# A change to a kernel

A Trainium2 kernel in Tile for eight cores. Each change is traced through the code before it is run; then its result is given, and at the end why.

## The inputs

From the reference program:

~~~python
D_MODEL = 1024
BATCH = 1
SEQ = 512
DEPTH = 1
CONV_A_WIDTH = 512
CONV_A_K = 3
DN_HEADS = 8
DN_DK = 128
DN_DV = 128
DN_CONV_K = 5
CHUNK = 64
DN_QK = DN_HEADS * DN_DK
DN_VW = DN_HEADS * DN_DV
N_BRANCH = 2
D_FF = 2816
N_MOD = 9
EPS = 1e-6
SPLIT_SIZES = (
    CONV_A_WIDTH,
    CONV_A_WIDTH,
    CONV_A_WIDTH,
    2 * DN_QK + DN_VW,
    DN_VW,
    4 * DN_HEADS,
    N_BRANCH * D_MODEL,
)
IN_COLS = sum(SPLIT_SIZES)
SPLIT_OFFSETS = tuple(int(v) for v in np.cumsum(SPLIT_SIZES)[:-1])
kernel_name = "bidir_hybrid_conv_gdn_macaron_adaln"
_drawn_inputs = setup_float32
def setup_float32(seed: int = 0) -> dict:
    key = jax.random.key(0)
    ks = jax.random.split(key, 24)
    L = DEPTH
    f32 = jnp.float32
    def nrm(k, shape, fan_in):
        return jax.random.normal(k, shape, f32) * (fan_in ** -0.5)
    def gain(k, shape):
        return 1.0 + 0.02 * jax.random.normal(k, shape, f32)
    def a_log(k):
        return jnp.log(jax.random.uniform(k, (L, DN_HEADS), f32, minval=1.0, maxval=16.0))
    def dt_bias(k):
        dt = jnp.exp(jax.random.uniform(k, (L, DN_HEADS), f32,
                                        minval=math.log(1e-3), maxval=math.log(1e-1)))
        return dt + jnp.log(-jnp.expm1(-dt))
    return {
        "x": jax.random.normal(ks[0], (BATCH, SEQ, D_MODEL), f32),
        "c": jax.random.normal(ks[1], (BATCH, D_MODEL), f32),
        "w_ada": nrm(ks[2], (L, D_MODEL, N_MOD * D_MODEL), D_MODEL),
        "b_ada": 0.02 * jax.random.normal(ks[3], (L, N_MOD * D_MODEL), f32),
        "norm_ffn1": gain(ks[4], (L, D_MODEL)),
        "w_ffn1_up": nrm(ks[5], (L, D_MODEL, 2 * D_FF), D_MODEL),
        "w_ffn1_down": nrm(ks[6], (L, D_FF, D_MODEL), D_FF),
        "norm_mix": gain(ks[7], (L, D_MODEL)),
        "w_in": nrm(ks[8], (L, D_MODEL, IN_COLS), D_MODEL),
        "conv_a": nrm(ks[9], (L, CONV_A_K, CONV_A_WIDTH), CONV_A_K),
        "conv_dn": nrm(ks[10], (L, DN_CONV_K, 2 * DN_QK + DN_VW), DN_CONV_K),
        "a_log_fwd": a_log(ks[11]),
        "dt_bias_fwd": dt_bias(ks[12]),
        "a_log_bwd": a_log(ks[13]),
        "dt_bias_bwd": dt_bias(ks[14]),
        "dn_norm": gain(ks[15], (L, DN_DV)),
        "w_a_out": nrm(ks[16], (L, CONV_A_WIDTH, D_MODEL), CONV_A_WIDTH),
        "w_b_out": nrm(ks[17], (L, DN_VW, D_MODEL), DN_VW),
        "w_out": nrm(ks[18], (L, D_MODEL, D_MODEL), D_MODEL),
        "norm_ffn2": gain(ks[19], (L, D_MODEL)),
        "w_ffn2_up": nrm(ks[20], (L, D_MODEL, 2 * D_FF), D_MODEL),
        "w_ffn2_down": nrm(ks[21], (L, D_FF, D_MODEL), D_FF),
        "norm_final": gain(ks[22], (D_MODEL,)),
    }
def setup_float32(seed=0):
    import zlib
    import numpy as np
    out = dict(_drawn_inputs(seed))
    spreads = {}
    factors = {'norm_ffn1': 5.49,
     'norm_mix': 2.816,
     'a_log_bwd': 2.843,
     'dn_norm': 45.808,
     'norm_ffn2': 22.89,
     'norm_final': 7.839}
    for name, (base, spread) in spreads.items():
        noise = np.random.default_rng([zlib.crc32(name.encode()), seed]).standard_normal(out[name].shape)
        drawn = base * np.exp(spread * noise) if base else spread * noise
        out[name] = __import__('jax').numpy.asarray(drawn.astype(out[name].dtype))
    for name, factor in factors.items():
        out[name] = (out[name] * factor).astype(out[name].dtype)
    return out
def setup_inputs():
    return {k: jnp.asarray(v).astype(jnp.bfloat16) for k, v in setup_float32(0).items()}
~~~

## The kernel

This version passes the check below. Parts that the changes do not touch are left out, as marked.

~~~python
import numpy as np
import ml_dtypes
import concourse.bass as bass
from concourse import mybir
BF = mybir.dt.bfloat16
F32 = mybir.dt.float32
AF = mybir.ActivationFunctionType
OP = mybir.AluOpType
GROUPS = [list(range(8))]
EPS = 1e-6
T = [34, 30]
N = [272, 240]
OFF = [0, 272]
TOFF = [0, 34]
HID = [(0, 128), (128, 128), (256, 96)]
def input_shard_spec():
    ax = ("core_a", "core_b", "hbm")
    return {k: (None, ax) for k in ("a_log_fwd", "a_log_bwd", "dt_bias_fwd", "dt_bias_bwd")}
def bcast(ap, axis, n):
    a = ap.unsqueeze(axis)
    shape = list(a.shape)
    shape[axis] = n
    return a.broadcast_to(shape)
def level_masks():
    r = np.arange(128)[:, None]
    c = np.arange(128)[None, :]
    m = np.zeros((128, 7, 2, 128), np.float32)
    for l in range(7):
        s = 1 << l
        same = (r // (2 * s)) == (c // (2 * s))
        up = same & ((r // s) % 2 == 0) & ((c // s) % 2 == 1)
        m[:, l, 0, :] = -up.astype(np.float32)
        m[:, l, 1, :] = -up.T.astype(np.float32)
    return m.reshape(128, 7 * 256).astype(ml_dtypes.bfloat16)
def kernel(tc, ins, outs):
    nc = tc.nc
    ET = mybir.EngineType
    with tc.manual_schedule(engines={ET.PE, ET.Activation, ET.DVE, ET.SP}):
        build(tc, ins, outs)
def build(tc, ins, outs):
    nc = tc.nc
    out = outs[0]
    V, S, G, PE = nc.vector, nc.scalar, nc.gpsimd, nc.tensor
# ... lines 44 to 58 left out
    with tc.sbuf_pool(name="sb", bufs=1) as sb, tc.sbuf_pool(name="wk", bufs=2) as wk, tc.psum_pool(name="pp", bufs=1) as pp:
        def psum(name, tag="ps"):
            return pp.tile([128, 512], F32, name=name, tag=tag, bufs=6 if tag == "ps" else 2)
        def psum16(name, tag="ps"):
            return pp.tile([128, 1024], BF, name=name, tag=tag, bufs=6 if tag == "ps" else 2)
        def st(shape, dt, name, tag=None):
            return sb.tile(shape, dt, name=name) if tag is None else sb.tile(shape, dt, name=name, tag=tag)
        def tmp(name, w=272, p=128):
            return wk.tile([p, w], F32, name=name, tag="f32a", bufs=8)
        def kp(ap):
            return ap.rearrange("(k p) c -> p k c", p=128)
        def ld(out_, in_):
            nc.sync.dma_start(out=out_, in_=in_)
        silu_set = lambda: S.preload_act_table_set("silu_and_others")
        ln_set = lambda: S.preload_act_table_set("natural_log_exp_and_others")
        def gather(src, dst, stream, pat):
            with tc.collective(replica_groups=GROUPS, shared_outs=[dst], sems=1, stream=stream) as cc:
                inc = cc.remote_dma_broadcast_einops(dst, src, remote_sem=cc.sems[0], repeat=pat)
                cc.wait_inc(cc.sems[0], inc, acquire=[dst])
        def a2a(src, dst, stream):
            with tc.collective(replica_groups=GROUPS, shared_outs=[dst], sems=1, stream=stream) as cc:
                inc = cc.remote_dma_broadcast_einops(dst, src, remote_sem=cc.sems[0], rearrange="R p S f -> S p R f")
                cc.wait_inc(cc.sems[0], inc, acquire=[dst])
        silu_set()
        cT = st([128, 8], BF, "cT")
        S.dma_start(out=cT[:], in_=ins["c"][0].rearrange("(p k) -> p k", p=128))
# ... lines 85 to 98 left out
        def load_nw(i, ap):
            ld(nw[:, i, :], ap.rearrange("(b p) -> p b", p=128))
# ... lines 101 to 103 left out
        def up_piece(t, src, k0, k1):
            v = kp(src)
            for j in range(2):
                ld(t[:, k0:k1, j, :], v[:, k0:k1, bass.ds(pid * 352 + 2816 * j, 352)])
        def load_dn(t, src):
            ld(t[:, 0:2, :], src[bass.ds(pid * 352, 256), :].rearrange("(m p) c -> p m c", p=128))
            ld(t[:96, 2, :], src[bass.ds(pid * 352 + 256, 96), :])
        def const_tile(val, name):
            t = st([128, 128], BF, name)
            G.memset(t[:], val)
            return t
# ... lines 115 to 118 left out
        ones_v = const_tile(1.0 / 128, "ones_v")
        ones_q = const_tile(1.0, "ones_q")
        ones_e = const_tile(128 * EPS, "ones_e")
        cact = st([128, 8], BF, "cact")
        S.activation(cact[:], cT[:], AF.Silu)
        ln_set()
        def matvec(w, nblk, bias, name):
            ps = psum("ps_" + name)
            for j in range(nblk):
                for k in range(8):
                    PE.matmul(ps[:, j:j + 1], lhsT=w[:, k, j * 128:(j + 1) * 128], rhs=cact[:, k:k + 1], start=(k == 0), stop=(k == 7))
            loc = st([128, nblk], F32, name + "_l")
            V.tensor_tensor(loc[:], ps[:, :nblk], bias[:], OP.add)
            full = st([128, 8, nblk], F32, name)
            gather(loc[:], full[:], name, "R p f -> S p R f")
            return full[:].rearrange("p r j -> p (r j)")
        ss = st([128, 4], F32, "ss")
        rs = st([128, 4], F32, "rs")
        u1 = [st([128, 8, N[h]], BF, f"u1_{h}", f"u13{h}") for h in range(2)]
        xn = st([128, 4, 1024], BF, "xn", "R4")
        pxa = [psum16(f"pxa{t}") for t in range(3)]
        pxb = [psum16(f"pxb{t}", "acc") for t in range(2)]
        wps = psum("wps")
        def warm(n):
            for _ in range(n):
                PE.matmul(wps[:], lhsT=ones_q[:], rhs=bcast(ones_q[:], 1, 4), start=True, stop=True)
        def xdst(b, h):
            if h == 0:
                return pxa[b // 3][:, (b % 3) * 272:(b % 3) * 272 + 272]
            return pxb[b // 4][:, (b % 4) * 240:(b % 4) * 240 + 240]
        def x_ss(t):
            if t % 2 == 0:
                S.activation(xn[:, t, :], xt[:, t, :], AF.Square, accum_out=ss[:, t:t + 1])
            else:
                V.scalar_tensor_tensor(xn[:, t, :], xt[:, t, :], 1.0, xt[:, t, :], OP.mult, OP.mult, accum_out=ss[:, t:t + 1])
        def x_rs(t):
            S.activation(rs[:, t:t + 1], ss[:, t:t + 1], AF.Ln, bias=epst[:, 0:1], scale=1.0 / 1024)
            S.activation(rs[:, t:t + 1], rs[:, t:t + 1], AF.Exp, scale=-0.5)
        def x_tr(t):
            V.tensor_scalar(xn[:, t, :], xt[:, t, :], rs[:, t:t + 1], None, OP.mult)
            for b in range(8):
                xb = xn[:, t, b * 128:(b + 1) * 128]
                if t < 2:
                    PE.transpose(xdst(b, 0)[:, t * 128:(t + 1) * 128], xb, ident[:])
                elif t == 2:
                    PE.transpose(xdst(b, 0)[:, 256:272], xb, ident[:, 0:16])
                else:
                    PE.transpose(xdst(b, 1)[:, 112:240], xb, ident[:])
        def x_tr2b():
            for b in range(8):
                PE.transpose(xdst(b, 1)[:, 0:112], xn[:, 2, b * 128:(b + 1) * 128], ident[:, 16:128])
# ... lines 170 to 173 left out
        ada2 = st([128, 8, 384], BF, "ada2")
        ld(ada2[:], wada[:, :, bass.ds(pid * 384 + 2048, 384)])
        bad2 = st([128, 3], BF, "bad2")
# ... lines 177 to 191 left out
        load_nw(1, ins["norm_mix"][0])
        warm(8)
        x_ss(0)
        x_rs(0)
        x_ss(1)
        x_tr(0)
        x_rs(1)
        x_ss(2)
        x_tr(1)
        x_rs(2)
        x_ss(3)
        x_tr(2)
        A1 = st([128, 8], F32, "A1")
        V.scalar_tensor_tensor(A1[:], m1[:, 8:16], 1.0, nw[:, 0, :], OP.add, OP.mult)
        sh1 = m1[:, 0:8]
        def u1_evac(h):
            for b in range(8):
                src = xdst(b, h)
                dst = u1[h][:, b, :]
                if b in (1, 4, 6):
                    S.activation(dst, src, AF.Identity, bias=sh1[:, b:b + 1], scale=A1[:, b:b + 1])
                else:
                    V.tensor_scalar(dst, src, A1[:, b:b + 1], sh1[:, b:b + 1], OP.mult, OP.add)
        u1_evac(0)
        x_rs(3)
        class Ffn:
            def __init__(f, name, rhs, wup, wd):
                f.name, f.rhs, f.wup, f.wd = name, rhs, wup, wd
                f.hT = [st([128, 3, N[h]], BF, f"{name}_hT{h}", f"hT{h}") for h in range(2)]
                f.bank = {}
            def mm(f, h, m, j, k):
                n = N[h]
                o, w = HID[m]
                p = f.bank[h, m, j]
                r = f.rhs(h, k)
                o_ = p[:w, :n] if len(r.shape) == 2 else p[:w, :n].rearrange("p (r t) -> p r t", r=8)
                PE.matmul(o_, lhsT=f.wup[:, k, j, o:o + w], rhs=r, start=(k == 0), stop=(k == 7))
            def alloc(f, h, m, tag="ps"):
                for j in range(2):
                    f.bank[h, m, j] = psum(f"{f.name}u{j}", tag)
            def act(f, h, m):
                n, w = N[h], HID[m][1]
                s1 = tmp("fs1")
                S.activation(s1[:w, :n], f.bank[h, m, 0][:w, :n], AF.Silu)
                V.tensor_tensor(f.hT[h][:w, m, :], s1[:w, :n], f.bank[h, m, 1][:w, :n], OP.mult)
            def up(f, h, m, tag="ps"):
                f.alloc(h, m, tag)
                for j in range(2):
                    for k in range(8):
                        f.mm(h, m, j, k)
                f.act(h, m)
            def up_k(f, h, hook, hook0):
                for m in range(3):
                    f.alloc(h, m)
                for k0 in (0, 4):
                    if k0 == 4:
                        hook0()
                    for m in range(3):
                        for j in range(2):
                            for k in range(k0, k0 + 4):
                                f.mm(h, m, j, k)
                        if k0 == 4 and m == 1:
                            hook()
                            f.act(h, 0)
                            f.act(h, 1)
                f.act(h, 2)
            def down_init(f, h):
                f.part = st([128, 8, 8 * T[h]], BF, f"{f.name}_part{h}", f"u13{h}")
                return f.part
            def down(f, h, b, gain):
                n, t = N[h], T[h]
                p = psum(f"{f.name}d")
                for m, (o, w) in enumerate(HID):
                    PE.matmul(p[:, :n], lhsT=f.wd[:w, m, b * 128:(b + 1) * 128], rhs=f.hT[h][:w, m, :], start=(m == 0), stop=(m == 2))
                src = p[:, :n].rearrange("p (s t) -> p s t", s=8)
                dst = f.part[:].rearrange("p s (b t) -> p s b t", b=8)[:, :, b, :]
                if b % 2 == 0:
                    V.tensor_scalar(dst, src, gain[:, b:b + 1], None, OP.mult)
                else:
                    S.activation(dst, src, AF.Identity, scale=gain[:, b:b + 1])
            def send(f, h):
                rc = st([128, 8, 8 * T[h]], BF, f"{f.name}_rc{h}", f"rc{h}")
                a2a(f.part[:], rc[:], f"{f.name}{h}")
                return rc
        def reduce8(h, rc, res, name):
            t, o = T[h], TOFF[h]
            p = psum(name)
            pv = p[:, :8 * t].rearrange("p (b t) -> p b t", b=8)
            for i, r in enumerate(res):
                PE.matmul(pv, lhsT=ident[:], rhs=r[:, :, o:o + t], start=(i == 0), stop=False)
            for r in range(8):
                PE.matmul(p[:, :8 * t], lhsT=ident[:], rhs=rc[:, r, :], start=False, stop=(r == 7))
            return pv
        class Norm:
            def __init__(f, src, n, A, sh, dst, sfx):
                f.n, f.sh, f.dst, f.sfx = n, sh, dst, sfx
                f.sq = wk.tile([128, 8, n], BF, name="nsq" + sfx, tag="nsq")
                S.activation(f.sq[:], src, AF.Square)
                f.ha = wk.tile([128, 8, n], F32, name="nha" + sfx, tag="f32a", bufs=8)
                V.tensor_tensor(f.ha[:], src, bcast(A, 2, n), OP.mult)
            def ones(f):
                f.p = psum("nps")
                for b in range(8):
                    PE.matmul(f.p[:, :f.n], lhsT=ones_d[:], rhs=f.sq[:, b, :], start=(b == 0), stop=(b == 7))
            def fin(f):
                n = f.n
                r = wk.tile([128, n], F32, name="nr" + f.sfx, tag="nr")
                S.activation(r[:], f.p[:, :n], AF.Ln, bias=epst[:, 0:1])
                S.activation(r[:], r[:], AF.Exp, scale=-0.5)
                if f.sh is None:
                    V.tensor_tensor(f.dst, f.ha[:], bcast(r[:], 1, 8), OP.mult)
                else:
                    t1 = wk.tile([128, 8, n], F32, name="nt" + f.sfx, tag="f32a", bufs=8)
                    V.tensor_tensor(t1[:], f.ha[:], bcast(r[:], 1, 8), OP.mult)
                    V.tensor_tensor(f.dst, t1[:], bcast(f.sh, 2, n), OP.add)
        def ffn_run(f, gain, res, red_hook, norm_args, after_norm, mid=lambda: None, sent1=lambda: None):
            rc = [None, None]
            f.down_init(0)
            f.up(1, 0, "acc")
            for b in range(8):
                f.down(0, b, gain)
            rc[0] = f.send(0)
            mid()
            f.up(1, 1)
            f.up(1, 2)
            ln_set()
            pv = reduce8(0, rc[0], res, f.name + "r0")
            nm = Norm(pv, T[0], *norm_args(0))
            f.down_init(1)
            f.down(1, 0, gain)
            f.down(1, 1, gain)
            nm.ones()
            red_hook(0, pv)
            nm.fin()
            after_norm(0)
            for b in range(2, 8):
                f.down(1, b, gain)
            rc[1] = f.send(1)
            sent1()
            pv = reduce8(1, rc[1], res, f.name + "r1")
            nm = Norm(pv, T[1], *norm_args(1))
            nm.ones()
            red_hook(1, pv)
            nm.fin()
            after_norm(1)
        win = ins["w_in"][0]
        winv = kp(win)
# ... lines 339 to 343 left out
        def ld_wdn(j):
            ld(wdn[:, j, :, :], winv[:, :, bass.ds(pid * 128 + 1536 + 1024 * j, 128)])
        f1 = Ffn("f1", lambda h, k: u1[h][:, k, :], up1, dn1)
        m2l = []
        def xb_tail():
            x_tr2b()
            x_tr(3)
            u1_evac(1)
            silu_set()
        f1.up_k(0, lambda: m2l.append(matvec(ada2, 3, bad2, "m2")), xb_tail)
        m2 = m2l[0]
        pxo = psum16("pxo", "acc")
        for b in range(8):
            PE.transpose(pxo[:, b * 64:(b + 1) * 64], xo[:, b * 128:(b + 1) * 128], ident[:64, :64])
        xoT = st([128, 8, 64], BF, "xoT")
        V.tensor_copy(xoT[:].rearrange("p b t -> p (b t)"), pxo[:, :512])
        g1 = st([128, 8], F32, "g1")
        V.tensor_scalar(g1[:], m2[:, 0:8], 0.5, None, OP.mult)
        sh2 = m2[:, 8:16]
        A2 = st([128, 8], F32, "A2")
        V.scalar_tensor_tensor(A2[:], m2[:, 16:24], 1.0, nw[:, 1, :], OP.add, OP.mult)
        V.memset(wcb[0:1, 0, 0:1], 0.0)
        ld(wcb[:, :, 64:96], winv[:, :, 5632:5664])
# ... lines 367 to 374 left out
        hres = st([128, 8, 64], F32, "hres")
        uo2 = [st([128, 8, T[h]], BF, f"u2o{h}") for h in range(2)]
        msk_n = st([128, 16, 128], BF, "msk")
        bad3 = st([128, 4], BF, "bad3")
        ada3 = st([128, 8, 512], BF, "ada3", "ada1")
        late = {}
        def f1_hook(h, pv):
            V.tensor_copy(hres[:, :, TOFF[h]:TOFF[h] + T[h]], pv)
            if h == 0:
                S.activation(nega[:], sc4[:, 0:2], AF.Exp)
                V.tensor_scalar(nega[:], nega[:], -1.0, None, OP.mult)
        def f1_sent():
            V.memset(msk_n[0:1, 0, 0:1], 0.0)
            ld(msk_n[:].rearrange("p a c -> p (a c)"), c_msk[:, :])
            for j in range(2):
                ld(wvc[:, :, j, :], winv[:, :, bass.ds(pid * 64 + 512 * (2 - j), 64)])
            step_a()
        def f1_after(h):
            gather(uo2[h][:], u2[h][:], f"u2{h}", "R p b t -> S p R b t")
            if h == 1:
                V.memset(ada3[0:1, 0, 0:1], 0.0)
                ld(ada3[:], wada[:, :, bass.ds(pid * 512 + 5120, 512)])
                ld(bad3[:], bada[bass.ds(pid * 512 + 5120, 512)].rearrange("(j p) -> p j", p=128))
                load_nw(2, ins["norm_ffn2"][0])
                load_nw(3, ins["norm_final"])
                wao = late["wao"] = st([128, 4, 1024], BF, "wao", "R4")
                ld(wao[:], kp(ins["w_a_out"][0]))
                wbo = late["wbo"] = st([128, 8, 1024], BF, "wbo", "R1")
                for k in range(0, 8, 4):
                    ld(wbo[:, k:k + 4, :], kp(ins["w_b_out"][0])[:, k:k + 4, :])
                wo = late["wo"] = st([128, 8, 1024], BF, "wo", "R2")
                for k in range(0, 8, 4):
                    ld(wo[:, k:k + 4, :], kp(ins["w_out"][0])[:, k:k + 4, :])
# ... lines 408 to 424 left out
        hdn = st([128, 1], F32, "hdn")
        def mix_consts():
            V.memset(wdn[0:1, 2, 0, 0:1], 0.0)
            ld_wdn(2)
# ... lines 429 to 436 left out
            for i in range(3):
                for j in range(2):
                    V.tensor_scalar(dga[:, i, j * 64:j * 64 + 64], ident[:64, :64], tapaf[:, i:i + 1], None, OP.mult)
            V.tensor_copy(dt2[:], sc4[:, 2:4])
            V.tensor_copy(hdn[:], dnn[:])
# ... lines 442 to 449 left out
        cbs = st([128, 512], BF, "cbs")
        msk = msk_n[:, 0:14, :]
        negm = msk_n[:, 14:16, :]
        SEG = [(0, 270), (270, 512)]
        fq = []
        def fill(n=1):
            while n > 0 and fq:
                if next(fq[0], "end") == "end":
                    fq.pop(0)
                else:
                    n -= 1
        def drain():
            while fq:
                fill(1)
        def proj(h, w, m, name, box):
            n = N[h]
            p = psum(name)
            box.append(p)
            for k in range(8):
                PE.matmul(p[:m, :n].rearrange("p (r t) -> p r t", r=8), lhsT=w(k), rhs=u2[h][:, :, k, :], start=(k == 0), stop=(k == 7))
                if k == 3:
                    yield
        def p_cbba(h):
            n, o = N[h], OFF[h]
            box = []
            yield from proj(h, lambda k: wcb[:, k, :], 96, "pcb", box)
            p = box[0]
            S.activation(baT[64:96, o:o + n], p[64:96, :n], AF.Copy)
            S.activation(cbs[0:64, o:o + n], p[0:64, :n], AF.Copy)
        def p_qkv(h, j):
            n, o = N[h], OFF[h]
            box = []
            yield from proj(h, lambda k: wdn[:, j, k, :], 128, "pqkv", box)
            p = box[0]
            if j == 0:
                S.activation(pre[j][:, 2 + o:2 + o + n], p[:, :n], AF.Copy)
            else:
                V.tensor_copy(pre[j][:, 2 + o:2 + o + n], p[:, :n])
            yield
        def conv_mm(h, j):
            s0, s1 = SEG[h]
            n = s1 - s0
            p = psum("cv")
            for i in range(5):
                PE.matmul(p[:, :n], lhsT=dg[:, j, i, :], rhs=pre[j][:, s0 + i:s1 + i], start=(i == 0), stop=(i == 4))
            return p
        def c_q(h):
            s0, s1 = SEG[h]
            p = conv_mm(h, 0)
            S.activation(yqT[:, s0:s1], p[:, :s1 - s0], AF.Silu)
            G.tensor_tensor(sqqT[:, s0:s1], yqT[:, s0:s1], yqT[:, s0:s1], OP.mult)
            yield
        def c_v(h):
            s0, s1 = SEG[h]
            p = conv_mm(h, 2)
            S.activation(yvT[:, s0:s1], p[:, :s1 - s0], AF.Silu)
            yield
        def p_z(h):
            n, o = N[h], OFF[h]
            box = []
            yield from proj(h, lambda k: wdn[:, 3, k, :], 128, "pz", box)
            zt = tmp("zt")
            S.activation(zt[:, :n], box[0][:, :n], AF.Silu)
            G.tensor_scalar(zw[:, o:o + n], zt[:, :n], hdn[:], None, OP.mult)
            yield
        def p_g(h, j):
            n, t, to = N[h], T[h], TOFF[h]
            box = []
            yield from proj(h, lambda k: wg[:, j, k, :], 128, "pg", box)
            gt = tmp("gt")
            S.activation(gt[:, :n], box[0][:, :n], AF.Tanh, scale=0.5)
            G.tensor_scalar(gpay[:, :, j, to:to + t], gt[:, :n].rearrange("p (s t) -> p s t", s=8), 0.5, 0.5, OP.mult, OP.add)
            yield
        def p_vc(h):
            n, o = N[h], OFF[h]
            box = []
            yield from proj(h, lambda k: wvc[:, k, :, :].rearrange("p j c -> p (j c)"), 128, "pvc", box)
            p = box[0]
            cvs = tmp("cvs", p=64)
            S.activation(cvs[:, :n], p[64:128, :n], AF.Copy)
            V.tensor_tensor(cpre[:, 1 + o:1 + o + n], cvs[:, :n], p[:64, :n], OP.mult)
            S.activation(cbs[64:128, o:o + n], cbs[0:64, o:o + n], AF.Copy)
            yield
        def conv_a():
            p = psum("cva")
            for i in range(3):
                PE.matmul(p[:, :512], lhsT=dga[:, i, :], rhs=cpre[:, i:i + 512], start=(i == 0), stop=(i == 2))
            for h in range(2):
                n, o, t, to = N[h], OFF[h], T[h], TOFF[h]
                V.tensor_tensor(gpay[:, :, 2, to:to + t], p[:, o:o + n].rearrange("p (s t) -> p s t", s=8),
                                cbs[:, o:o + n].rearrange("p (s t) -> p s t", s=8), OP.mult)
        def u4(ap):
            return ap.rearrange("p (u i) -> p u i", u=4)
        class Grp:
            def __init__(f, g):
                f.g = g
                f.cs = [2 * g, 2 * g + 1]
            def tile(f, shape, dt, name):
                return st(shape, dt, f"{name}{f.g}")
            def ks(f, t, c):
                o = f.cs[c] * 128
                return t[:, o:o + 128]
            def dec_a(f):
# ... lines 553 to 557 left out
                f.xs = wk.tile([128, 4, 2], F32, name="xs")
                V.tensor_scalar(f.xs[:, 0:2, :], pv[:, 0:2, :], -1.0, None, OP.mult)
                V.tensor_tensor(f.xs[:, 2:4, :], pv[:, 2:4, :], bcast(dt2[:], 2, 2), OP.add)
                f.ax = wk.tile([128, 4, 2], F32, name="ax")
# ... lines 562 to 564 left out
                sp = wk.tile([128, 4, 2], F32, name="sp")
                V.scalar_tensor_tensor(sp[:], f.xs[:], 0.0, f.ax[:], OP.max, OP.add)
                f.gg = f.tile([128, 2, 2], F32, "gg")
                V.tensor_tensor(f.gg[:], sp[:, 2:4, :], bcast(nega[:], 2, 2), OP.mult)
                f.beta = f.tile([128, 2, 2], F32, "beta")
                S.activation(f.beta[:], sp[:, 0:2, :], AF.Exp, scale=-1.0)
            def dec_b(f):
                f.pgc = psum("pgc")
                for d in range(2):
                    PE.matmul(f.pgc[:, d * 2:d * 2 + 2], lhsT=tri_t[:, d, :], rhs=f.gg[:, d, :], start=True, stop=True)
                f.pgb = psum("pgb")
                for u in range(4):
                    PE.matmul(f.pgb[:, u * 128:(u + 1) * 128], lhsT=f.gg[:, u // 2, u % 2:u % 2 + 1].broadcast_to([128, 128]), rhs=tri_t[:, u // 2, :], start=(u == 0), stop=False, skip_group_check=True)
            def dec_c(f):
                f.gc = f.tile([128, 4], F32, "gc")
                V.tensor_copy(f.gc[:], f.pgc[:, :4])
                f.e1 = wk.tile([128, 4, 128], F32, name="e1", bufs=1)
            def e1_ts(f, u):
                V.tensor_scalar(f.e1[:, u, :], f.pgb[:, u * 128:(u + 1) * 128], f.gc[:, u:u + 1], 0.0, OP.subtract, OP.max)
            def dec_d(f):
                S.activation(f.e1[:], f.e1[:], AF.Exp, scale=-1.0)
                f.egc = wk.tile([128, 4], F32, name="egc")
                S.activation(f.egc[:], f.gc[:], AF.Exp)
            def front(f):
                h = f.g
                s0, s1 = SEG[h]
                m = s1 - s0
                yield from p_cbba(h)
                yield from p_qkv(h, 1)
                f.dec_a()
                yield "k"
                yield 2
                p = conv_mm(h, 1)
                xm = tmp("xm")
                V.tensor_scalar(xm[:, :m], p[:, :m], -80.0, None, OP.max)
                sg = tmp("sg")
                S.activation(sg[:, :m], xm[:, :m], AF.Exp, scale=-1.0)
                S.activation(sg[:, :m], sg[:, :m], AF.Ln, bias=1.0)
                S.activation(sg[:, :m], sg[:, :m], AF.Exp, scale=-1.0)
                f.dec_b()
                f.dec_c()
                f.e1_ts(0)
                f.e1_ts(1)
                yk = tmp("yk")
                V.tensor_tensor(yk[:, :m], xm[:, :m], sg[:, :m], OP.mult)
                sq = wk.tile([128, 272], BF, name="sqk")
                V.tensor_tensor(sq[:, :m], yk[:, :m], yk[:, :m], OP.mult)
                yield 3
                p2 = psum("kss")
                PE.matmul(p2[:, :m], lhsT=ones_q[:], rhs=sq[:, :m], start=True, stop=True)
                r = tmp("rk")
                S.activation(r[:, :m], p2[:, :m], AF.Ln, bias=epst[:, 0:1])
                S.activation(r[:, :m], r[:, :m], AF.Exp, scale=-0.5)
                f.e1_ts(2)
                f.e1_ts(3)
                f.dec_d()
                V.tensor_tensor(knT[:, s0:s1], yk[:, :m], r[:, :m], OP.mult)
                yield 2
                pk = psum("pkk")
                for c in range(2):
                    PE.matmul(pk[:, c * 128:(c + 1) * 128], lhsT=f.ks(knT, c), rhs=f.ks(knT, c), start=True, stop=True)
                f.A = f.tile([128, 2, 2, 128], BF, "A")
                f.X = f.tile([128, 2, 2, 128], BF, "X")
                f.T = f.tile([128, 2, 2, 128], BF, "T")
                f.acc = [psum(f"acc{d}", "acc") for d in range(2)]
                for d in range(2):
                    for c in range(2):
                        V.scalar_tensor_tensor(f.A[:, d, c, :], pk[:, c * 128:(c + 1) * 128], f.beta[:, d, c:c + 1], f.e1[:, d * 2 + c, :], OP.mult, OP.mult)
                    V.tensor_tensor(f.T[:, d], f.A[:, d], bcast(msk[:, 1 - d, :], 1, 2), OP.mult)
                    yield 1
                    PE.matmul(f.acc[d][:].rearrange("p (u i) -> p u i", u=4), lhsT=ident[:], rhs=bcast(ident[:], 1, 4), start=True, stop=False, skip_group_check=True)
                    for c in range(2):
                        PE.matmul(f.acc[d][:, c * 128:(c + 1) * 128], lhsT=f.T[:, d, c, :], rhs=ident[:], start=False, stop=False, skip_group_check=True)
                    PE.matmul(f.acc[d][:, 256:512], lhsT=ident[:], rhs=f.T[:, d].rearrange("p c i -> p (c i)"), start=False, stop=False, skip_group_check=True)
                    S.activation(f.X[:, d].rearrange("p c i -> p (c i)"), f.acc[d][:, :256], AF.Copy)
                    S.activation(f.T[:, d].rearrange("p c i -> p (c i)"), f.acc[d][:, 256:], AF.Copy)
            def post(f):
                f.bkg = wk.tile([128, 4], F32, name="bkg")
                V.tensor_tensor(f.bkg[:], f.egc[:], f.beta[:].rearrange("p d c -> p (d c)"), OP.mult)
                ptk = psum16("ptk")
                for c in range(2):
                    PE.transpose(ptk[:, c * 128:(c + 1) * 128], f.ks(knT, c), ident[:])
                kv = ptk[:, :256].rearrange("p (c i) -> p c i", c=2)
                f.krow = f.tile([128, 2, 128], BF, "krow")
                S.activation(f.krow[:], kv, AF.Copy)
                f.kbg = f.tile([128, 2, 2, 128], BF, "kbg")
                for d in range(2):
                    G.tensor_tensor(f.kbg[:, d], f.krow[:], bcast(f.bkg[:, d * 2:d * 2 + 2], 2, 128), OP.mult)
                yield
                f.egr = f.tile([128, 4, 128], F32, "egr")
                S.activation(f.egr[:], u4(f.pgb[:]), AF.Exp)
                for d in range(2):
                    PE.matmul(f.pgb[:, d * 256:(d + 1) * 256].rearrange("p (c i) -> p c i", c=2), lhsT=ident[:], rhs=bcast(negm[:, d, :], 1, 2), start=False, stop=True, skip_group_check=True)
                f.e2 = f.tile([128, 4, 128], F32, "e2")
                f.ngc = f.tile([128, 4], F32, "ngc")
                V.tensor_scalar(f.ngc[:], f.gc[:], -1.0, None, OP.mult)
                yield
                for u in range(4):
                    S.activation(f.e2[:, u, :], f.pgb[:, u * 128:(u + 1) * 128], AF.Exp, bias=f.ngc[:, u:u + 1])
                    if u % 2 == 1:
                        yield
                f.ktl = f.tile([128, 2, 2, 128], BF, "ktl")
                for d in range(2):
                    li = 127 if d == 0 else 0
                    for c in range(2):
                        G.tensor_scalar(f.ktl[:, d, c, :], f.krow[:, c, :], f.e2[:, d * 2 + c, li:li + 1], None, OP.mult)
                yield
            def vpart(f):
                ptv = psum16("ptv")
                for c in range(2):
                    PE.transpose(ptv[:, c * 128:(c + 1) * 128], f.ks(yvT, c), ident[:])
                f.vb = f.tile([128, 2, 2, 128], BF, "vb")
                for d in range(2):
                    V.tensor_tensor(f.vb[:, d], ptv[:, :256].rearrange("p (c i) -> p c i", c=2), bcast(f.beta[:, d, :], 2, 128), OP.mult)
                yield
            def qpart(f):
                pq = psum("pqk")
                for c in range(2):
                    PE.matmul(pq[:, c * 128:(c + 1) * 128], lhsT=f.ks(knT, c), rhs=f.ks(yqT, c), start=True, stop=True)
                f.at = f.tile([128, 2, 2, 128], BF, "at")
                V.tensor_tensor(f.at[:], bcast(pq[:, :256].rearrange("p (c i) -> p c i", c=2), 1, 2), f.e2[:].rearrange("p (d c) i -> p d c i", d=2), OP.mult)
                f.qg = f.tile([128, 2, 2, 128], BF, "qg")
                o = f.cs[0] * 128
                G.tensor_tensor(f.qg[:], bcast(yqT[:, o:o + 256].rearrange("p (c i) -> p c i", c=2), 1, 2),
                                f.egr[:].rearrange("p (d c) i -> p d c i", d=2), OP.mult)
                yield
            def inv(f, l, d):
                s = 1 << l
                def cut(ap, par):
                    return ap.rearrange("p c (a z j) -> p c a z j", z=2, j=s)[:, :, :, par, :]
                pc = 1 - d
                p = psum("inv")
                pv = p[:, :128].rearrange("p (c a j) -> p c a j", c=2, j=s)
                for c in range(2):
                    PE.matmul(pv[:, c], lhsT=f.A[:, d, c, :], rhs=f.X[:, d, c, :].rearrange("p (a z j) -> p a z j", z=2, j=s)[:, :, pc, :], start=True, stop=True)
                V.tensor_tensor(cut(zP[l][:, d], pc), pv, cut(bcast(msk[:, 2 * l + d, :], 1, 2), pc), OP.mult)
            def upd(f, l, d):
                s = 1 << l
                pc = 1 - d
                P = zP[l][:, d]
                xa = f.acc[d][:, 0:256].rearrange("p (c i) -> p c i", c=2)
                ta = f.acc[d][:, 256:512].rearrange("p (c i) -> p c i", c=2)
                def cut(ap, par):
                    return ap.rearrange("p c (a z j) -> p c a z j", z=2, j=s)[:, :, :, par, :]
                for c in range(2):
                    PE.matmul(cut(xa, pc)[:, c], lhsT=f.T[:, d, c, :], rhs=cut(P, pc)[:, c], start=False, stop=(l == 6), skip_group_check=True)
                if l < 6:
                    for c in range(2):
                        PE.matmul(cut(ta, d)[:, c], lhsT=P[:, c, :], rhs=cut(f.T[:, d], d)[:, c], start=False, stop=(l == 5), skip_group_check=True)
                if d == 0:
                    S.activation(cut(f.X[:, d], pc), cut(xa, pc), AF.Copy)
                    if l < 6:
                        V.tensor_copy(cut(f.T[:, d], d), cut(ta, d))
                else:
                    V.tensor_copy(cut(f.X[:, d], pc), cut(xa, pc))
                    if l < 6:
                        S.activation(cut(f.T[:, d], d), cut(ta, d), AF.Copy)
            def chain(f):
                for l in range(1, 7):
                    f.inv(l, 0)
                    f.inv(l, 1)
                    fill()
                    f.upd(l, 0)
                    f.upd(l, 1)
                    fill()
            def wt(f):
                f.wtn = f.tile([128, 2, 2, 128], BF, "wtn")
                for d in range(2):
                    p = psum("pw")
                    for c in range(2):
                        PE.matmul(p[:, c * 128:(c + 1) * 128], lhsT=f.kbg[:, d, c, :], rhs=f.X[:, d, c, :], start=True, stop=True)
                    dst = f.wtn[:, d].rearrange("p c i -> p (c i)")
                    if d == 0:
                        V.tensor_scalar(dst, p[:, :256], -1.0, None, OP.mult)
                    else:
                        S.activation(dst, p[:, :256], AF.Copy, scale=-1.0)
        Sst = [[None] * 4, [None] * 4]
        vns = [[None] * 4, [None] * 4]
        grp = [Grp(0), Grp(1)]
        def scan_step(d, s):
            c = s if d == 0 else 3 - s
            g, cc = grp[c // 2], c % 2
            p = psum("pvn")
            PE.matmul(p[:, :128], lhsT=g.X[:, d, cc, :], rhs=g.vb[:, d, cc, :], start=True, stop=(s == 0))
            if s > 0:
                PE.matmul(p[:, :128], lhsT=g.wtn[:, d, cc, :], rhs=Sst[d][s - 1][:], start=False, stop=True)
            vn = st([128, 128], BF, f"vn{d}{s}")
            if d == 0:
                V.tensor_copy(vn[:], p[:, :128])
            else:
                S.activation(vn[:], p[:, :128], AF.Copy)
            vns[d][c] = vn
            if s < 3:
                p2 = psum("pst2")
                PE.matmul(p2[:, :128], lhsT=g.ktl[:, d, cc, :], rhs=vn[:], start=True, stop=True)
                sn = st([128, 128], BF, f"S{d}{s}")
                if s == 0:
                    V.tensor_copy(sn[:], p2[:, :128])
                else:
                    li = 127 if d == 0 else 0
                    V.scalar_tensor_tensor(sn[:], Sst[d][s - 1][:], g.egr[:, d * 2 + cc, li:li + 1], p2[:, :128], OP.mult, OP.add)
                Sst[d][s] = sn
# ... lines 767 to 782 left out
        def out_fin(g, po):
            sq = wk.tile([128, 256], BF, name="osq")
            S.activation(sq[:], po[:, :256], AF.Square)
            t0 = g * 256
            y1 = tmp("oy1")
            V.tensor_tensor(y1[:, :256], po[:, :256], zw[:, t0:t0 + 256], OP.mult)
            pm = psum("pom")
            PE.matmul(pm[:, :256], lhsT=ones_e[:], rhs=sqqT[:, t0:t0 + 256], start=True, stop=False)
            PE.matmul(pm[:, :256], lhsT=ones_v[:], rhs=sq[:], start=False, stop=True)
            r = tmp("orr")
            S.activation(r[:, :256], pm[:, :256], AF.Ln, bias=epst[:, 1:2])
            S.activation(r[:, :256], r[:, :256], AF.Exp, scale=-0.5)
            if g == 0:
                V.tensor_tensor(yb[:, 0:7, 0:34], y1[:, 0:238].rearrange("p (s t) -> p s t", t=34), r[:, 0:238].rearrange("p (s t) -> p s t", t=34), OP.mult)
                V.tensor_tensor(yb[:, 7, 0:18], y1[:, 238:256], r[:, 238:256], OP.mult)
            else:
                V.tensor_tensor(yb[:, 7, 18:34], y1[:, 0:16], r[:, 0:16], OP.mult)
                V.tensor_tensor(yb[:, :, 34:64], y1[:, 16:256].rearrange("p (s t) -> p s t", t=30), r[:, 16:256].rearrange("p (s t) -> p s t", t=30), OP.mult)
        def run(gen):
            for x in gen:
                if x:
                    fill(x)
        gown = st([128, 8, 3, 64], BF, "gown")
        def gates():
            conv_a()
            a2a(gpay[:].rearrange("p s a t -> p s (a t)"), gown[:].rearrange("p s a t -> p s (a t)"), "gates")
            up2 = late["up2"] = st([128, 8, 2, 352], BF, "up2", "W")
            dn2 = late["dn2"] = st([128, 3, 1024], BF, "dn2", "dn")
            up_piece(up2, ins["w_ffn2_up"][0], 0, 8)
            load_dn(dn2, ins["w_ffn2_down"][0])
            yield
        fr0 = grp[0].front()
        def step_a():
            for x in fr0:
                if x == "k":
                    break
        ffn_run(f1, g1, [xoT], f1_hook, lambda h: (A2[:], sh2, uo2[h][:], f"a{h}"), f1_after, mix_consts, f1_sent)
        fq += [p_qkv(0, 0), p_qkv(0, 2), p_vc(0)]
        run(fr0)
        drain()
        fq += [grp[0].post(), grp[1].front(), p_qkv(1, 0), p_qkv(1, 2), p_vc(1)]
        grp[0].chain()
        grp[0].wt()
        drain()
        fq += [grp[1].post()]
        drain()
        silu_set()
        fq += [c_v(0), c_q(0), c_v(1), grp[0].vpart(), grp[0].qpart(), c_q(1), grp[1].vpart(), grp[1].qpart(), p_g(0, 0), p_g(0, 1),
               p_z(0), p_g(1, 0), p_g(1, 1), p_z(1), gates()]
        grp[1].chain()
        grp[1].wt()
        scan_step(0, 0)
        fill(2)
        scan_step(0, 1)
        drain()
        ln_set()
        scan_step(1, 0)
        scan_step(0, 2)
        scan_step(1, 1)
        scan_step(0, 3)
        m3 = matvec(ada3, 4, bad3, "m3")
        scan_step(1, 2)
        po1 = out_mm(1)
        scan_step(1, 3)
        out_fin(1, po1)
        po0 = out_mm(0)
        out_fin(0, po0)
        yr = st([128, 8, 64], BF, "yr")
        a2a(yb[:], yr[:], "yb")
        A3 = st([128, 8], F32, "A3")
        V.scalar_tensor_tensor(A3[:], m3[:, 16:24], 1.0, nw[:, 2, :], OP.add, OP.mult)
        g2, sh3 = m3[:, 0:8], m3[:, 8:16]
        g3 = st([128, 8], F32, "g3")
        V.tensor_scalar(g3[:], m3[:, 24:32], 0.5, None, OP.mult)
        nf = st([128, 8], F32, "nf")
        V.tensor_copy(nf[:], nw[:, 3, :])
# ... lines 859 to 862 left out
        V.tensor_copy(yaT[64:128, :, :], gv[64:128, :, 1, 2, :])
        pza = psum("pza")
        for m in range(8):
            for r in range(4):
                PE.matmul(pza[:, m * 64:(m + 1) * 64], lhsT=wao[:, r, m * 128:(m + 1) * 128], rhs=yaT[:, r, :], start=(r == 0), stop=(r == 3))
        mga = st([128, 8, 64], F32, "mga")
        V.tensor_tensor(mga[:], pza[:].rearrange("p (b t) -> p b t", b=8), gown[:, :, 0, :], OP.mult)
        pzb = psum("pzb")
        for m in range(8):
            for r in range(8):
                PE.matmul(pzb[:, m * 64:(m + 1) * 64], lhsT=wbo[:, r, m * 128:(m + 1) * 128], rhs=yr[:, r, :], start=(r == 0), stop=(r == 7))
        mgb = st([128, 8, 64], F32, "mgb", "mo")
        V.tensor_tensor(mgb[:], pzb[:].rearrange("p (b t) -> p b t", b=8), gown[:, :, 1, :], OP.mult)
        mg = st([128, 8, 64], BF, "mg")
        V.tensor_tensor(mg[:], mgb[:], mga[:], OP.add)
        pwo = psum("pwo")
        for m in range(8):
            for r in range(8):
                PE.matmul(pwo[:, m * 64:(m + 1) * 64], lhsT=wo[:, r, m * 128:(m + 1) * 128], rhs=mg[:, r, :], start=(r == 0), stop=(r == 7))
        mo = st([128, 8, 64], F32, "mo", "mo")
        V.tensor_tensor(mo[:], pwo[:].rearrange("p (b t) -> p b t", b=8), bcast(g2, 2, 64), OP.mult)
        h2 = st([128, 8, 64], F32, "h2")
        V.tensor_tensor(h2[:], mo[:], hres[:], OP.add)
        h2h = st([128, 8, 64], BF, "h2h")
        h2l = st([128, 8, 64], BF, "h2l")
        u3 = [st([128, 8, 8, T[h]], BF, f"u3_{h}", f"u13{h}") for h in range(2)]
        uo3 = [st([128, 8, T[h]], BF, f"u3o{h}") for h in range(2)]
        for h in range(2):
            nm = Norm(h2[:, :, TOFF[h]:TOFF[h] + T[h]], T[h], A3[:], sh3, uo3[h][:], f"b{h}")
            nm.ones()
            nm.fin()
            gather(uo3[h][:], u3[h][:], f"u3{h}", "R p b t -> S p R b t")
        silu_set()
        S.activation(h2h[:], h2[:], AF.Copy)
        V.tensor_tensor(h2l[:], h2[:], h2h[:], OP.subtract)
        f2 = Ffn("f2", lambda h, k: u3[h][:, :, k, :], late["up2"], late["dn2"])
        yf = [st([128, 8, T[h]], BF, f"yf{h}") for h in range(2)]
        outv = out[0]
        def f2_after(h):
            t = T[h]
            pf = psum16("pf")
            for b in range(8):
                PE.transpose(pf[:t, b * 128:(b + 1) * 128], yf[h][:, b, :], ident[:])
            yrow = st([t, 1024], BF, f"yrow{h}", f"xo{h}")
            V.tensor_copy(yrow[:, :512], pf[:t, :512])
            S.activation(yrow[:, 512:], pf[:t, 512:], AF.Copy)
            fin = st([t, 8, 1024], BF, f"fin{h}", f"R{h + 1}")
            gather(yrow[:], fin[:], f"fin{h}", "R p f -> S p R f")
            nc.sync.dma_start(out=outv[OFF[h]:OFF[h] + N[h], :].rearrange("(r t) c -> t r c", r=8), in_=fin[:])
# ... lines 912 to 915 left out
~~~

## The check

Each version is built for the chip and then run in the instruction-level simulator with its race detector on. The run must end, and the outputs must be finite and agree with the reference within bounds. A version can fail by a data race, a semaphore race, a deadlock, NaN or inf, wrong values, a read of memory that it has not written, or a refusal by the build. The simulator fills memory that was never written with NaN and refuses most reads of bytes that still belong to an earlier tile. Tile gives a tile its slot at its first write; tiles of one tag take their slots in the order in which the code first writes them, while other ready work may be reordered; a deadlock over slots is found when the kernel is built.

## Change 1, to the kernel above

~~~diff
--- before.py
+++ after.py
@@ -122,13 +122,15 @@
         cact = st([128, 8], BF, "cact")
         S.activation(cact[:], cT[:], AF.Silu)
         ln_set()
-        def matvec(w, nblk, bias, name):
-            ps = psum("ps_" + name)
+        def matvec(w, nblk, bias, name, bank=None):
+            ps = psum("ps_" + name) if bank is None else bank
+            o = 0 if bank is None else 500
             for j in range(nblk):
                 for k in range(8):
-                    PE.matmul(ps[:, j:j + 1], lhsT=w[:, k, j * 128:(j + 1) * 128], rhs=cact[:, k:k + 1], start=(k == 0), stop=(k == 7))
+                    PE.matmul(ps[:, o + j:o + j + 1], lhsT=w[:, k, j * 128:(j + 1) * 128], rhs=cact[:, k:k + 1],
+                              start=(k == 0 and bank is None), stop=(k == 7), skip_group_check=(bank is not None))
             loc = st([128, nblk], F32, name + "_l")
-            V.tensor_tensor(loc[:], ps[:, :nblk], bias[:], OP.add)
+            V.tensor_tensor(loc[:], ps[:, o:o + nblk], bias[:], OP.add)
             full = st([128, 8, nblk], F32, name)
             gather(loc[:], full[:], name, "R p f -> S p R f")
             return full[:].rearrange("p r j -> p (r j)")
@@ -138,10 +140,10 @@
         xn = st([128, 4, 1024], BF, "xn", "R4")
         pxa = [psum16(f"pxa{t}") for t in range(3)]
         pxb = [psum16(f"pxb{t}", "acc") for t in range(2)]
-        wps = psum("wps")
-        def warm(n):
+        def warm(n, w=4):
+            p = psum("wps")
             for _ in range(n):
-                PE.matmul(wps[:], lhsT=ones_q[:], rhs=bcast(ones_q[:], 1, 4), start=True, stop=True)
+                PE.matmul(p[:, :w * 128], lhsT=ones_q[:], rhs=bcast(ones_q[:], 1, w), start=True, stop=True)
         def xdst(b, h):
             if h == 0:
                 return pxa[b // 3][:, (b % 3) * 272:(b % 3) * 272 + 272]
@@ -199,7 +201,6 @@
         x_ss(2)
         x_tr(1)
         x_rs(2)
-        x_ss(3)
         x_tr(2)
         A1 = st([128, 8], F32, "A1")
         V.scalar_tensor_tensor(A1[:], m1[:, 8:16], 1.0, nw[:, 0, :], OP.add, OP.mult)
@@ -213,6 +214,7 @@
                 else:
                     V.tensor_scalar(dst, src, A1[:, b:b + 1], sh1[:, b:b + 1], OP.mult, OP.add)
         u1_evac(0)
+        x_ss(3)
         x_rs(3)
         class Ffn:
             def __init__(f, name, rhs, wup, wd):
@@ -304,7 +306,7 @@
                     t1 = wk.tile([128, 8, n], F32, name="nt" + f.sfx, tag="f32a", bufs=8)
                     V.tensor_tensor(t1[:], f.ha[:], bcast(r[:], 1, 8), OP.mult)
                     V.tensor_tensor(f.dst, t1[:], bcast(f.sh, 2, n), OP.add)
-        def ffn_run(f, gain, res, red_hook, norm_args, after_norm, mid=lambda: None, sent1=lambda: None):
+        def ffn_run(f, gain, res, red_hook, norm_args, after_norm, mid=lambda: None, sent1=lambda: None, nwarm=6):
             rc = [None, None]
             f.down_init(0)
             f.up(1, 0, "acc")
@@ -328,6 +330,7 @@
                 f.down(1, b, gain)
             rc[1] = f.send(1)
             sent1()
+            warm(nwarm)
             pv = reduce8(1, rc[1], res, f.name + "r1")
             nm = Norm(pv, T[1], *norm_args(1))
             nm.ones()
@@ -350,7 +353,7 @@
             x_tr(3)
             u1_evac(1)
             silu_set()
-        f1.up_k(0, lambda: m2l.append(matvec(ada2, 3, bad2, "m2")), xb_tail)
+        f1.up_k(0, lambda: m2l.append(matvec(ada2, 3, bad2, "m2", f1.bank[0, 0, 0])), xb_tail)
         m2 = m2l[0]
         pxo = psum16("pxo", "acc")
         for b in range(8):
@@ -388,6 +391,7 @@
             ld(msk_n[:].rearrange("p a c -> p (a c)"), c_msk[:, :])
             for j in range(2):
                 ld(wvc[:, :, j, :], winv[:, :, bass.ds(pid * 64 + 512 * (2 - j), 64)])
+            warm(4)
             step_a()
         def f1_after(h):
             gather(uo2[h][:], u2[h][:], f"u2{h}", "R p b t -> S p R b t")
@@ -453,6 +457,8 @@
         SEG = [(0, 270), (270, 512)]
         fq = []
         def fill(n=1):
+            if not fq:
+                warm(1, 2)
             while n > 0 and fq:
                 if next(fq[0], "end") == "end":
                     fq.pop(0)
@@ -719,8 +725,8 @@
                     V.tensor_copy(cut(f.X[:, d], pc), cut(xa, pc))
                     if l < 6:
                         S.activation(cut(f.T[:, d], d), cut(ta, d), AF.Copy)
-            def chain(f):
-                for l in range(1, 7):
+            def chain(f, l0, l1):
+                for l in range(l0, l1):
                     f.inv(l, 0)
                     f.inv(l, 1)
                     fill()
@@ -816,20 +822,20 @@
             for x in fr0:
                 if x == "k":
                     break
-        ffn_run(f1, g1, [xoT], f1_hook, lambda h: (A2[:], sh2, uo2[h][:], f"a{h}"), f1_after, mix_consts, f1_sent)
+        ffn_run(f1, g1, [xoT], f1_hook, lambda h: (A2[:], sh2, uo2[h][:], f"a{h}"), f1_after, mix_consts, f1_sent, 2)
         fq += [p_qkv(0, 0), p_qkv(0, 2), p_vc(0)]
         run(fr0)
         drain()
-        fq += [grp[0].post(), grp[1].front(), p_qkv(1, 0), p_qkv(1, 2), p_vc(1)]
-        grp[0].chain()
+        fq += [grp[1].front(), grp[0].post(), p_qkv(1, 2), p_qkv(1, 0), p_vc(1)]
+        grp[0].chain(1, 7)
         grp[0].wt()
-        drain()
         fq += [grp[1].post()]
+        grp[1].chain(1, 3)
         drain()
         silu_set()
         fq += [c_v(0), c_q(0), c_v(1), grp[0].vpart(), grp[0].qpart(), c_q(1), grp[1].vpart(), grp[1].qpart(), p_g(0, 0), p_g(0, 1),
                p_z(0), p_g(1, 0), p_g(1, 1), p_z(1), gates()]
-        grp[1].chain()
+        grp[1].chain(3, 7)
         grp[1].wt()
         scan_step(0, 0)
         fill(2)
@@ -849,6 +855,7 @@
         out_fin(0, po0)
         yr = st([128, 8, 64], BF, "yr")
         a2a(yb[:], yr[:], "yb")
+        warm(6)
         A3 = st([128, 8], F32, "A3")
         V.scalar_tensor_tensor(A3[:], m3[:, 16:24], 1.0, nw[:, 2, :], OP.add, OP.mult)
         g2, sh3 = m3[:, 0:8], m3[:, 8:16]
@@ -875,6 +882,7 @@
         V.tensor_tensor(mgb[:], pzb[:].rearrange("p (b t) -> p b t", b=8), gown[:, :, 1, :], OP.mult)
         mg = st([128, 8, 64], BF, "mg")
         V.tensor_tensor(mg[:], mgb[:], mga[:], OP.add)
+        warm(3)
         pwo = psum("pwo")
         for m in range(8):
             for r in range(8):
@@ -892,6 +900,7 @@
             nm.ones()
             nm.fin()
             gather(uo3[h][:], u3[h][:], f"u3{h}", "R p b t -> S p R b t")
+            warm(5)
         silu_set()
         S.activation(h2h[:], h2[:], AF.Copy)
         V.tensor_tensor(h2l[:], h2[:], h2h[:], OP.subtract)
~~~

### Trace

1. The diff, in order.
 - `matvec`: an optional `bank`, columns 500 up, `start=False`, group check off.
 - `warm`: allocates its own `wps` tile (tag `ps`, 6 slots) per call; width `w*128`.
 - `x_ss(3)` moves after `u1_evac(0)`; it touches `xn[:,3]` and `ss[:,3:4]`.
 - `ffn_run`: `warm(nwarm)` after `sent1()`; 6 by default, 2 for f1.
 - `up_k` hook: m2 goes into `f1.bank[0, 0, 0]`.
 - `f1_sent`: `warm(4)` before `step_a()`.
 - `fill`: `warm(1, 2)` when `fq` is empty.
 - `chain(f, l0, l1)`: a level range.
 - Main sequence: `grp[1].front()` goes ahead of `grp[0].post()`, `p_qkv(1, 2)` ahead of `p_qkv(1, 0)`; group 1's levels 1 and 2 run before the drain, 3 to 6 after it.
 - `warm(6)`, `warm(3)` and `warm(5)` near the tail.

2. m2 in a shared bank. Does `start=False` at columns 500 to 502 add onto old data? `bank[0,0,0]` gets `start=(k == 0)` with `p[:128, :272]` as its first matmul. By the Trainium skill's PSUM page, that first matmul clears the written-bits of the whole 2 KiB bank on all four quadrants and sets only its own columns. Columns 500, 501 and 502 are therefore clear. The k=0 matvec product overwrites and k=1 to 7 accumulate. The hook runs at m == 1 of the second half, after m=0 has finished k=4 to 7, and no further start hits this bank before `act(h, 0)`. Hidden columns end at 272, so there is no overlap. `V.tensor_tensor(loc[:], ps[:, o:o + nblk], ...)` reads what was written. This closes at the clear by the first up matmul.

3. The same bank is read by DVE (`loc`) and by ACT (`AF.Silu`). Is that a bank collision? Tile serializes same-bank pairs of different engines within one tensor, and this is one tensor. DVE reads first in code order and, in this bank, waits only for matmuls issued before it, so there is no cycle.

4. `x_ss(3)`. Does anything need `ss[:,3:4]` earlier? `x_rs(3)` follows it immediately, and `x_tr(3)` runs in `xb_tail`. For t=3 the odd branch runs on DVE, after the evacuations. Writer precedes reader, so this closes.

5. `warm`. A `wps` tile has no reader, so its release depends only on its own matmuls. With w=4 the output is 512 fp32 columns, one bank; with w=2 it is 256. `ones_q` is written by `G.memset` early. Each call waits for a `ps` slot; in the printed calls the holders are earlier evacuated tiles or a few live ones (`pgb`), so six slots leave room.

6. `fill` schedule before the change, counted by yields. `post` yields 5 times: after `kbg`, after `ngc`, at u=1, at u=3, at the end. `front` yields 9 times: 1 in `p_cbba`, 2 in `p_qkv`, then `"k"`, 2, 3, 2, and one in each of two d trips. `grp[0].chain` calls `fill()` 12 times, two per level. With `post` first, fills 1 to 5 take its yields, fill 6 ends it and takes front yield 1, and fill 12 takes front yield 7, the `yield 2` just before `pk`. Group 1's `f.acc` was thus not written until the drain after the chain.

7. The schedule now, with front first. Fill 1 (l=1) takes front yield 1. Fill 7 (l=4, first) takes yield 7. Fill 8 (l=4, second) runs `pk`, calls `f.acc = [psum(f"acc{d}", "acc") ...]`, and stops at the d=0 yield. Fill 9 (l=5, after `inv(5,0)` and `inv(5,1)`) resumes and issues `PE.matmul(f.acc[d][:]..., lhsT=ident[:], ..., start=True, ...)` for d=0, the first write of group 1's `acc0`. Fill 10 (l=5, after both `upd` calls) runs d=1, the first write of `acc1`, ends front and takes post yield 1.

8. Is an `acc` slot free at fill 9? `bufs=6 if tag == "ps" else 2` gives two slots. Both belong to group 0's `acc0` and `acc1`, written in `run(fr0)`. Group 0 still has `upd(5, 0)` and `upd(5, 1)` to issue, then l=6. `upd` does `PE.matmul(cut(xa, pc)[:, c], ..., start=False, ...)` into `f.acc[d]`, and copies from it follow. So neither old tile has had its last access when group 1's `acc0` wants a slot.

9. Can the old tile's release come from another queue while PE waits? At the m2 hook of the earlier kernel that worked: a seventh `ps` tile waited on a later-written `Silu`, but the reader was ACT, which was not behind PE's wait. Here the remaining accessors include PE matmuls of `upd(5, 0)`, `upd(5, 1)` and level 6, written after the waiting matmul. `tc.manual_schedule(engines={ET.PE, ...})` includes PE, so the code order is taken as PE's order. The chain is: group 1's `acc0` matmul waits for the release of a group 0 `acc` tile; that release waits for PE's level 6 `upd` matmuls and the copies after them; those sit behind the waiting matmul on PE. The cycle is closed.

10. Could group 1's `acc0` take a different slot? Another tile of tag `acc` (`pxb`, `pxo`, the f1 `up(1, 0, "acc")` banks) precedes group 0's pair, and all are finished; they add no slot. The tag has two slots in total and both are live until l=6. A slot is given at the first write, so delaying past the `psum` call from fill 8 to fill 9 does not help, since l=5 and l=6 updates of both directions are still ahead.

11. Would the rest hold? `grp[0].wt()` needs `kbg`, written in post before its first yield, taken at fill 10. After the chain post has reached u=1. `grp[1].chain(1, 3)` needs `A`, `X`, `T` of group 1, all issued by fill 10. `c_v`, `c_q` and `vpart` still queue after the drain, so `pre` is filled. Swapping `p_qkv` calls only changes which `pre[j]` is written first. The tail `warm` calls touch only their own tiles. `out_mm`, `mix_consts` and part of `dec_a` are left out; nothing here rests on them.

12. Weighing. The m2 bank sharing and the warm matmuls close. The one fault found is the reorder of `fq`: group 1's accumulators ask for the two `acc` slots at level 5 of group 0's chain, while group 0 still has PE work on them. It does not depend on timing, because PE's order is fixed, and slot deadlocks are found at build, before any numerical check. The forecast is a deadlock over the `acc` slots.

Verdict before the run: it deadlocks (chance of passing: 4 in 100).

### Result

The version deadlocked.

~~~text
concourse.bass_interp.DeadlockException: Deadlock detected!
Tile fin0_2107 (needed by I-2109, InstRemoteDMABroadcastHostgenTriggerAnt from kernel.py::75) is waiting for a slot of tag 'R1' of pool 'sb' (bufs=1); all of that tag's slots are held by wbo_777.
Tile acc0_1049 (needed by I-1062, InstMatmult from kernel.py::641) is waiting for a slot of tag 'acc' of pool 'pp' (bufs=2); all of that tag's slots are held by acc0_862, acc1_863.
Tile up2_1477 (needed by I-1479, InstDMACopy from kernel.py::71) is waiting for a slot of tag 'W' of pool 'sb' (bufs=1); all of that tag's slots are held by wall_260.
If the tiles on a line above must be live at the same time, raise bufs= for their tag or give some of them another tag.
Core 0, ins I-1063, InstMatmult from kernel.py::643 deadlocked waiting for instruction I-1062, InstMatmult from kernel.py::641 to start in instruction I-1063
Core 0, ins I-1064, InstMatmult from kernel.py::643 deadlocked waiting for instruction I-1063, InstMatmult from kernel.py::643 to start in instruction I-1064
Core 0, ins I-1064, InstMatmult from kernel.py::643 deadlocked waiting for instruction I-1062, InstMatmult from kernel.py::641 to start in instruction I-1064
Core 0, ins I-1065, InstMatmult from kernel.py::644 deadlocked waiting for instruction I-1063, InstMatmult from kernel.py::643 to start in instruction I-1065
Core 0, ins I-1065, InstMatmult from kernel.py::644 deadlocked waiting for instruction I-1062, InstMatmult from kernel.py::641 to start in instruction I-1065
Core 0, ins I-1065, InstMatmult from kernel.py::644 deadlocked waiting for instruction I-1064, InstMatmult from kernel.py::643 to start in instruction I-1065
Core 0, ins I-1066, InstActivation from kernel.py::645 deadlocked waiting for instruction I-1063, InstMatmult from kernel.py::643 to complete in instruction I-1066
Core 0, ins I-1066, InstActivation from kernel.py::645 deadlocked waiting for instruction I-1065, InstMatmult from kernel.py::644 to complete in instruction I-1066
[cut]
~~~

## Trying a fix

Steps 7 to 9 found it: acc0_1049, needed by I-1062 at line 641, waits for tag acc, held by acc0_862 and acc1_863. The R1 and W waits follow from it. Group 1's seeding must wait for group 0's level 6, with front still first.

~~~diff
--- before.py
+++ after.py
@@ -627,4 +627,5 @@
                 V.tensor_tensor(knT[:, s0:s1], yk[:, :m], r[:, :m], OP.mult)
                 yield 2
+            def seed(f):
                 pk = psum("pkk")
                 for c in range(2):
@@ -826,8 +827,10 @@
         fq += [p_qkv(0, 0), p_qkv(0, 2), p_vc(0)]
         run(fr0)
+        run(grp[0].seed())
         drain()
         fq += [grp[1].front(), grp[0].post(), p_qkv(1, 2), p_qkv(1, 0), p_vc(1)]
         grp[0].chain(1, 7)
         grp[0].wt()
+        run(grp[1].seed())
         fq += [grp[1].post()]
         grp[1].chain(1, 3)
~~~

Group 1's first acc write now follows every group 0 update in PE order. The twelve fills take seven yields of front and five of post, so kbg exists before wt, and A, X and T exist before chain(1, 3). By this count the ps slots suffice: mainly two pgb tiles, one projection and short-lived tiles. The remaining risk is a left-out line or a fault in the m2 bank or warm changes that the deadlock hid. Chance of passing: 87 in 100.

The patched version passed the check.

The pass confirms that seeding group 1 after group 0's last updates removes the slot cycle; the patched version was not run on a chip. It cures the fault, with `front` still first. It gives up more overlap than the slots need: `pk`, `f.A` and the first `f.T` use no `acc` slot, yet they too now wait for the chain and `grp[0].wt()`. By the code, moving only the `acc` part would also break the slot cycle. No hunk was tested alone.

## Why change 1 failed

Tile gives a tile its slot at its first write, and on an engine in manual order a write that waits for a slot also holds back every later instruction of that engine; it never gets the slot if the last uses of all the tiles that hold the slots are among these or wait for them, as the copies after group 0's level 6 `upd` matmuls do here. The rule comes from the check's text, `manual_schedule` and the message. Before the change, `post` went first, and the `drain()` after `grp[0].wt()` finished `front` once group 0's chain was done.

On a chip. The build stops while the instructions are being ordered, so no program exists and nothing reaches a chip.

The trace in hindsight. The forecast was right. Steps 7 to 9 decided it, and they hold; so do the counts in step 6 (fill 12 at `front` yield 7) and step 11 (`post` at u=1 after the chain). The message settles step 8, since it names both holders and the waiting matmult. It does not print the level; that rests on the count. The shared m2 bank (steps 2 and 3) and the warm tiles (step 5) are untouched by the repair and pass in the patched version. No deciding step rests on left-out lines.

To carry over. When generators that interleave work are reordered, count the yields to find where each tile's first write lands, and check that enough holders of that tag's slots can be released without any instruction that stands behind the waiting write on its in-order engine, whether that instruction uses the holder itself or another engine's last use of the holder waits for it.
